# A change to a kernel

A Trainium2 kernel in raw Bass. Each change is traced through the code before it is run; then its result is given, and at the end why.

## The inputs

From the reference program:

~~~python
D_MODEL = 1024
BATCH = 1
SEQ = 512
DEPTH = 1
DEC_BATCH = 8
DEC_SEQ = 16
PAST_LEN = 256
CHUNK = 64
Q_BLOCK = 128
MLSTM_WIDTH = D_MODEL // 2
DIFF_WIDTH = D_MODEL - MLSTM_WIDTH
MLSTM_V_DIM = 128
MLSTM_QK_DIM = MLSTM_V_DIM // 2
N_MLSTM_HEADS = MLSTM_WIDTH // MLSTM_V_DIM
DIFF_V_DIM = 128
DIFF_QK_DIM = DIFF_V_DIM // 2
N_DIFF_HEADS = DIFF_WIDTH // DIFF_V_DIM
ROPE_DIM = DIFF_QK_DIM // 4
ROPE_THETA = 500000.0
D_FF = 2816
N_ADA = 9
NORM_EPS = 1e-6
PROJ_SIZES = (N_MLSTM_HEADS * MLSTM_QK_DIM, N_MLSTM_HEADS * MLSTM_QK_DIM, N_MLSTM_HEADS * MLSTM_V_DIM,
              MLSTM_WIDTH, N_MLSTM_HEADS, N_MLSTM_HEADS,
              N_DIFF_HEADS * 2 * DIFF_QK_DIM, N_DIFF_HEADS * 2 * DIFF_QK_DIM, N_DIFF_HEADS * DIFF_V_DIM)
kernel_name = 'hybrid_mlstm_diffattn_streaming_step'
_drawn_inputs = setup_inputs
def setup_inputs(seed: int = 0) -> dict:
    key = jax.random.key(seed)
    ks = jax.random.split(key, 24)
    f32 = jnp.float32
    def nrm(k, shape, s):
        return jax.random.normal(k, shape, f32) * s
    return {
        'x_prompt': nrm(ks[0], (BATCH, SEQ, D_MODEL), 1.0),
        'x_sample': nrm(ks[1], (DEC_BATCH, DEC_SEQ, D_MODEL), 1.0),
        'cache_k': nrm(ks[2], (DEPTH, DEC_BATCH, PAST_LEN, N_DIFF_HEADS, 2 * DIFF_QK_DIM), 1.0),
        'cache_v': nrm(ks[3], (DEPTH, DEC_BATCH, PAST_LEN, N_DIFF_HEADS, DIFF_V_DIM), 1.0),
        'state_C': nrm(ks[4], (DEPTH, DEC_BATCH, N_MLSTM_HEADS, MLSTM_V_DIM, MLSTM_QK_DIM), 0.3),
        'state_n': nrm(ks[5], (DEPTH, DEC_BATCH, N_MLSTM_HEADS, MLSTM_QK_DIM), 1.0),
        'state_m': nrm(ks[6], (DEPTH, DEC_BATCH, N_MLSTM_HEADS), 0.5),
        'c_prompt': nrm(ks[7], (BATCH, D_MODEL), 1.0),
        'c_sample': nrm(ks[8], (DEC_BATCH, D_MODEL), 1.0),
        'w_ada': nrm(ks[9], (DEPTH, D_MODEL, N_ADA * D_MODEL), D_MODEL ** -0.5),
        'b_ada': nrm(ks[10], (DEPTH, N_ADA * D_MODEL), 0.01),
        'g_norm': 1.0 + nrm(ks[11], (DEPTH, 6, D_MODEL), 0.05),
        'w_ffn1_in': nrm(ks[12], (DEPTH, D_MODEL, 2 * D_FF), D_MODEL ** -0.5),
        'w_ffn1_out': nrm(ks[13], (DEPTH, D_FF, D_MODEL), D_FF ** -0.5),
        'w_in': nrm(ks[14], (DEPTH, D_MODEL, PROJ_WIDTH), D_MODEL ** -0.5),
        'b_igate': nrm(ks[15], (DEPTH, N_MLSTM_HEADS), 0.1),
        'b_fgate': jnp.linspace(3.0, 6.0, N_MLSTM_HEADS, dtype=f32)[None, :] + nrm(ks[16], (DEPTH, N_MLSTM_HEADS), 0.1),
        'g_mlstm': 1.0 + nrm(ks[17], (DEPTH, N_MLSTM_HEADS, MLSTM_V_DIM), 0.05),
        'g_diff': 1.0 + nrm(ks[18], (DEPTH, N_DIFF_HEADS, DIFF_V_DIM), 0.05),
        'lambda_qk': nrm(ks[19], (DEPTH, 4, DIFF_QK_DIM), 0.1),
        'w_out': nrm(ks[20], (DEPTH, D_MODEL, D_MODEL), D_MODEL ** -0.5),
        'w_ffn2_in': nrm(ks[21], (DEPTH, D_MODEL, 2 * D_FF), D_MODEL ** -0.5),
        'w_ffn2_out': nrm(ks[22], (DEPTH, D_FF, D_MODEL), D_FF ** -0.5),
    }
def setup_inputs(seed=0):
    import zlib
    import numpy as np
    out = dict(_drawn_inputs(seed))
    spreads = {}
    factors = {'b_igate': 8.0, 'g_mlstm': 4.234, 'g_diff': 2.87}
    for name, (base, spread) in spreads.items():
        noise = np.random.default_rng([zlib.crc32(name.encode()), seed]).standard_normal(out[name].shape)
        drawn = base * np.exp(spread * noise) if base else spread * noise
        out[name] = __import__('jax').numpy.asarray(drawn.astype(out[name].dtype))
    for name, factor in factors.items():
        out[name] = (out[name] * factor).astype(out[name].dtype)
    return out
~~~

## The kernel

This version passes the check below. Parts that the changes do not touch are left out, as marked.

~~~python
from contextlib import ExitStack
import concourse.bass as bass
from concourse import mybir
P = 128
D = 1024
KT = D // P
SEQ, DB, DS, PAST = 512, 8, 16, 256
TOK = SEQ + DB * DS
NT = TOK // P
NTP = SEQ // P
HALF = TOK // 2
DFF = 2816
FT = DFF // P
NADA = 9
NB = 1 + DB
HM = HD = 4
DQ, DV = 64, 128
# ... lines 18 to 21 left out
UNIT = 2048
ADA_COLS = UNIT // KT
ADA_UNITS = NADA * D // ADA_COLS
ADA_FIRST = 2 * D // ADA_COLS // 2
ADA_OUT = ADA_UNITS - 2 * ADA_FIRST - FT
# ... lines 27 to 35 left out
CI, CMP, CMS, CBM = _col(P), _col(P), _col(P), _col(DB)
CSEL, CS18, CROPE = _col(P), _col(NB), _col(NT * 24)
CHEAD, CPAIR, CONE, CDELTA, CSIGN = _col(HM * P), _col(2 * P), _col(P), _col(HM * DB), _col(2)
CW = _c
# ... lines 40 to 75 left out
def from_zero(eng, turns, body):
    body(0)
    with eng.Fori(1, turns) as t:
        body(t)
# ... lines 80 to 84 left out
KB = 1024
def build(nc, i, o):
    with ExitStack() as ctx:
        base = (nc.sbuf_base + 31) // 32 * 32
        def at(name, off, shape, dt=F32):
            return nc.alloc_sbuf_tensor_at(name, shape, dt, offset=base + off)
        def sem(name):
            return ctx.enter_context(nc.semaphore(name))
        X = at("resid", 0, [P, NT, D])
# ... lines 94 to 100 stand in the diff
        CON = at("const", FIX, [P, CW])
        off = FIX + CW * 4
# ... lines 103 to 111 left out
        MODT = fixed("mod_t", [P, NADA * KT, NB])
        BT = fixed("b_ada_t", [P, NADA * KT])
# ... lines 114 to 116 left out
        CT = fixed("c_t", [P, KT, 32])
        SCA = fixed("scale_t", [P, KT, NB])
# ... lines 119 to 121 left out
        AROW = fixed("mod_rows", [P, 2, ADA_COLS])
# ... lines 123 to 132 left out
        XN = at("x_norm", 138 * KB, [P, NT, D])
# ... lines 134 to 154 left out
        DQT = at("dq_t", M0, [P, HD, TOK]); M0 += 10 * KB
        DKT = at("dk_t", M0, [P, HD, TOK]); M0 += 10 * KB
# ... lines 157 to 205 left out
        PS = ctx.enter_context(nc.psum_tensor("ps", [P, 8, 512], F32))
        ident = CON[:, CI:CI + P]
        small_landed = sem("small_landed")
        x_landed = sem("x_landed")
# ... lines 210 to 220 stand in the diff
        f_mm = [sem(f"f_mm{s}") for s in range(2)]
        f_silu = sem("f_silu")
        f_act = sem("f_act")
# ... lines 224 to 240 left out
        x_norm = sem("x_norm")
        x_tr = sem("x_tr")
        sca_ready = sem("sca_ready")
        v_p = sem("v_p")
        v_s = sem("v_s")
        h_hi = sem("h_hi")
        h_lo = sem("h_lo")
# ... lines 248 to 250 left out
        g_half = sem("g_half")
        g_free = sem("g_free")
        k_sent = [sem(f"k_sent{s}") for s in range(2)]
        g_bank = sem("g_bank")
# ... lines 255 to 338 left out
        w_ada = i["w_ada"].rearrange("l (k p) n -> p (l k) n", p=P)
# ... lines 340 to 344 left out
        x_s = i["x_sample"].rearrange("b s d -> (b s) d")
        k_cache = i["cache_k"].rearrange("l b (k p) h d -> p (l b) k (h d)", p=P)
# ... lines 347 to 354 stand in the diff
            return T[:, s, 0:4 * n].rearrange("p (k n) -> p k n", k=4)
        block = ctx.enter_context(nc.Block())
        @block.sync
        def _(sp):
            sp.dma_start(CON[:, :], i["const"]).then_inc(small_landed, 16)
            sp.dma_start(CALL[0:1, :], i["c_prompt"]).then_inc(small_landed, 16)
            sp.dma_start(CALL[1:NB, :], i["c_sample"]).then_inc(small_landed, 16)
            sp.dma_start(BG[0:NADA * KT, 0, :], i["b_ada"].rearrange("l (r p) -> (l r) p", p=P)).then_inc(small_landed, 16)
# ... lines 363 to 381 stand in the diff
                        for s in range(2):
                            n = (2 * f + half) * OUT_TURNS + t
                            sp.wait_ge(k_hi[s], 2 * n)
# ... lines 385 to 401 stand in the diff
            ffn_out_loads(0)
            def mixer_loads():
                sp.wait_ge(g_bank, 7 * NT)
# ... lines 405 to 409 left out
                sp.dma_start(NNAT[:, :, :].rearrange("b h d -> b (h d)"), i["state_n"].rearrange("l b h d -> (l b) (h d)")).then_inc(mst_landed, 16)
# ... lines 411 to 423 stand in the diff
            for g, (name, c0, n) in enumerate(GROUPS):
# ... lines 425 to 427 left out
                for s in range(2):
                    sp.wait_ge(g_hi[s], g)
                    sp.wait_ge(g_lo[s], g)
                    v = grp_view(RAW, s, n)
# ... lines 432 to 465 left out
            for s in range(2):
                sp.wait_ge(f_hi[s], 2 * FT)
                sp.wait_ge(f_lo[s], 2 * FT)
            ffn_out_loads(1)
            for t in range(NT):
                sp.wait_ge(x_new, 2 * NT + t + 1)
                dst = o["y_prompt"].rearrange("b (t p) d -> (b t) p d", p=P)[t] if t < NTP else o["y_sample"].rearrange("b s d -> (b s) d")
                sp.dma_start(dst, X[:, t, :]).then_inc(y_out, 16)
            sp.wait_ge(y_out, 16 * NT)
        @block.scalar
        def _(act):
# ... lines 477 to 480 left out
            act.activation(CT[:, :, 0:NB], PS[:, 7, 0:KT * NB].rearrange("p (k b) -> p k b", k=KT), ACT.Copy).then_inc(c_silu, 1)
            def norm_rows(p):
                for t in range(NT):
# ... lines 484 to 487 left out
                    act.activation(XN[:, t, :], X[:, t, :], ACT.Square, accum_out=SS[:, 0, t:t + 1]).then_inc(x_sq, 1)
# ... lines 489 to 491 left out
                for t in range(NT - 2, NT):
# ... lines 493 to 512 stand in the diff
                    act.activation(V[:, k % 4, 0:SEQ], PS[:, 4 + k % 2, :], ACT.Identity, bias=shift[:, k, :],
# ... lines 514 to 526 stand in the diff
                act.activation(SIL[:, :].rearrange("p (a n) -> p a n", a=2), PS[:, 0:2, 0:HALF], ACT.Silu).then_inc(f_silu, 1)
            def out_hi(s, t, n):
                act.wait_ge(k_landed[s], 16 * (n + 1))
                act.wait_ge(k_mm[s], n)
                act.activation(WH[:, 0, s * 1024:s * 1024 + 512], RAW[:, 0, s * 1024:s * 1024 + 512], ACT.Copy).then_inc(k_hi[s], 1)
                act.activation(ASTH[:, s, :], ACTT[:, bass.ds(2 * t + s, 1), :].rearrange("p a n -> p (a n)"), ACT.Copy).then_inc(k_hi[s], 1)
            def roots_table():
                act.activation(WARM[:, :], CON[:, CONE:CONE + 1], ACT.Sqrt)
            def gate_evac(r, js):
                for j in js:
                    act.wait_ge(gate_mm, 4 * r + j + 1)
                    act.activation(GATE_BUF[r][2][:, j // 2, 512 * (j % 2):512 * (j % 2) + 512], PS[:, 5 + j % 3, :], ACT.Copy).then_inc(gate_rows, 1)
# ... lines 539 to 545 left out
            def ffn_out(f):
                n0 = 2 * f * OUT_TURNS
                def turn(t, ada=False):
                    out_hi(0, t, n0 + t)
                    if isinstance(t, int) and t == 0:
# ... lines 551 to 557 stand in the diff
                gate_evac(2 * f, range(3))
                turn(ADA_OUT + 2)
                gate_evac(2 * f, [3])
                with act.Fori(ADA_OUT + 3, OUT_TURNS) as t:
                    turn(t)
# ... lines 563 to 566 left out
                with act.Fori(1, OUT_TURNS) as t:
# ... lines 568 to 570 left out
                y_squares(2 * f, 1, out_bank(f, 1))
# ... lines 572 to 587 stand in the diff
            def grp_hi(g, s):
                n = 4 * GROUPS[g][2]
                act.wait_ge(g_landed[s], 16 * (g + 2))
                act.activation(WH[:, s, 0:n], RAW[:, s, 0:n], ACT.Copy).then_inc(g_hi[s], 1)
            for s in range(2):
                act.wait_ge(k_mm[s], 2 * OUT_TURNS)
            norm(1, lambda k: grp_hi(0, k) if k < 2 else None)
            def evac(g, t, out, cols, func=ACT.Copy, scale=1.0):
                act.wait_ge(g_bank, NT * g + t + 1)
                act.activation(out, cols, func, scale=scale).then_inc(g_free, 1)
# ... lines 598 to 602 left out
            def gate_columns():
# ... lines 604 to 608 left out
                act.activation(COLA[:, :, :], PS[:, 7, 0:NT * HM].rearrange("p (t h) -> p t h", t=NT), ACT.Copy).then_inc(cols_exp, 1)
                act.activation(COLE[:, :, :, :].rearrange("p a t h -> p (a t h)"), PS[:, 7, NT * HM:4 * NT * HM], ACT.Exp).then_inc(cols_exp, 1)
            for g in range(7):
                if g < 6:
                    n = 4 * GROUPS[g + 1][2]
                    act.wait_ge(g_landed[0], 16 * (g + 3))
                    act.wait_ge(g_half, g + 1)
                    act.activation(WH[:, 0, 0:n], RAW[:, 0, 0:n], ACT.Copy).then_inc(g_hi[0], 1)
# ... lines 617 to 639 left out
                if g < 6:
                    act.wait_ge(g_landed[1], 16 * (g + 3))
                    act.wait_ge(g_bank, NT * (g + 1))
                    act.activation(WH[:, 1, 0:n], RAW[:, 1, 0:n], ACT.Copy).then_inc(g_hi[1], 1)
                if g == 1:
                    log_forget()
            for c in range(NT):
                act.wait_ge(m_arg, c + 1)
                act.activation(ARG[c % 2][:, :, :], ARG[c % 2][:, :, :], ACT.Exp).then_inc(m_exp, 1)
                for pr in {3: (0,), 4: (1, 2, 3)}.get(c, ()):
                    act.wait_ge(st_tr, pr + 1)
                    act.activation(SCT[:, pr, :, 0:DV], PS[:, 7, :].rearrange("p (h v) -> p h v", h=HM), ACT.Copy).then_inc(st_t, 1)
# ... lines 652 to 696 left out
            def keys_t(b):
# ... lines 698 to 700 left out
                act.activation(KCT[b % 2][:, :, 0:P], PS[:, 6 * (b % 2), :].rearrange("p (h t) -> p h t", h=HD), ACT.Copy).then_inc(s_kta, 1)
            def probs_t(b):
# ... lines 703 to 705 left out
                act.activation(PTS[:, 0:2, :], PS[:, 4, 0:2 * P].rearrange("p (k n) -> p k n", k=2), ACT.Copy).then_inc(s_pt, 1)
                act.activation(PTS[0:DS, 2, :], PS[0:DS, 4, 2 * P:3 * P], ACT.Copy).then_inc(s_pt, 1)
            def out_copy(b):
# ... lines 709 to 711 left out
                for h in range(HD):
                    cols = slice(h * DV, (h + 1) * DV)
# ... lines 714 to 738 left out
            for k in range(KT):
# ... lines 740 to 746 left out
                if k % 4 == 0:
                    act.activation(HTH[:, k:k + 4, SEQ:TOK], PS[:, 7, :].rearrange("p (j t) -> p j t", j=4), ACT.Copy)
                act.activation(HTH[:, k, 0:SEQ], PS[:, 5 + k % 2, :], ACT.Copy).then_inc(hh_hi, 1)
            act.wait_ge(g_half, 8)
            grp_hi(8, 0)
            gate_evac(1, range(4))
            y_squares(1, 0, lambda t: (g_bank, NT * 7 + t + 1))
            grp_hi(8, 1)
            roots_table()
# ... lines 756 to 766 stand in the diff
            residual(2)
        @block.tensor
        def _(pe):
            def mm(out, lhsT, rhs, start=True, stop=True):
                return pe.matmul(out, lhsT, rhs, start=start, stop=stop)
            pe.wait_ge(small_landed, 16 * 5)
            pe.wait_ge(c_silu, 1)
            for k in range(KT):
                q = pe.transpose(PS[:, 7, k * NB:(k + 1) * NB], CSI[:, k * P:(k + 1) * P], ident[0:NB, 0:NB])
            q.then_inc(c_tr, 1)
            pe.transpose(PS[:, 6, 0:NADA * KT], BG[0:NADA * KT, 0, :], ident[0:NADA * KT, 0:NADA * KT])
# ... lines 778 to 805 stand in the diff
                    if k < KT:
                        if k >= 2:
                            pe.wait_ge(v_p, KT * p + k - 1)
                            pe.wait_ge(v_s, KT * p + k - 1)
                        for t in range(NT):
                            dst = PS[:, 4 + k % 2, t * P:(t + 1) * P] if t < NTP else PS[:, 6 + k % 2, 0:P]
# ... lines 812 to 835 stand in the diff
                pe.wait_ge(f_lo[s], n + 1)
                pe.wait_ge(f_act if s else f_silu, n)
                for k in range(KT):
                    q = ffn_block(s, k)
                q.then_inc(f_mm[s], 1)
# ... lines 841 to 853 left out
            def ffn_out(f):
                for half in range(2):
                    n0 = (2 * f + half) * OUT_TURNS
                    def free(t):
# ... lines 858 to 861 left out
                        elif t == 2:
# ... lines 863 to 871 stand in the diff
                                out_mm(s, n).then_inc(k_mm[s], 1)
                    if half == 0:
                        if f == 0:
# ... lines 875 to 888 stand in the diff
                        turns(ADA_OUT + 2, OUT_TURNS - 1)
# ... lines 890 to 895 left out
            def gate_mms(r, js):
                pe.wait_ge(gate_bc, 2 * (r + 1))
                for j in js:
                    if j == 3:
                        pe.wait_ge(gate_rows, 4 * r + 1)
# ... lines 901 to 919 stand in the diff
                    pe.wait_ge(g_lo[half], 1)
                wh, wl = grp_view(WH, half, n), grp_view(WL, half, n)
                for t in range(NTP):
                    th, tl = (T[:, k, t * P:(t + 1) * P] for T in (HTH, HTL))
                    mm(PS[:, t, 0:n], th, wh[:, k % 4, :], k == 0, False)
                    mm(PS[:, t, 0:n], th, wl[:, k % 4, :], False, False)
                    q = mm(PS[:, t, 0:n], tl, wh[:, k % 4, :], False, k == KT - 1)
                    if k == KT - 1:
                        q.then_inc(g_bank, 1)
            norm(1, project_block)
            def project(g, s, t):
# ... lines 931 to 936 left out
                wh, wl = grp_view(WH, s, n), grp_view(WL, s, n)
# ... lines 938 to 952 left out
            def gate_transposes():
                pe.wait_ge(g_free, NT)
                for c in range(2):
                    for t in range(NT):
                        dst = PS[0:HM, 5 + c, t * P:(t + 1) * P] if t < NTP else PS[0:HM, 7, c * P:(c + 1) * P]
# ... lines 958 to 975 left out
            def segment_weights():
# ... lines 977 to 982 left out
                pe.transpose(PS[0:DB, 7, 40:44], WSR[:, 40:48], ident[0:HM, 0:HM]).then_inc(seg_mm, 1)
# ... lines 984 to 1168 left out
            def s_out(b):
# ... lines 1170 to 1175 left out
                mm(PS[:, 5, :], PTS[0:DS, 2, :], VN[b % 3][:, :], False, True).then_inc(s_o, 1)
# ... lines 1177 to 1186 left out
            def output_block(k):
# ... lines 1188 to 1191 left out
                wh, wl = grp_view(WH, half, n), grp_view(WL, half, n)
                for t in range(NT):
# ... lines 1194 to 1197 left out
                    if k == KT - 1:
                        q.then_inc(g_bank, 1)
                        if t == 0:
                            gate_mms(1, [3])
                if k == 3:
                    q.then_inc(g_half, 1)
# ... lines 1204 to 1225 left out
            for s in range(2):
                for t in range(NT):
# ... lines 1228 to 1230 left out
                    if s == 1:
                        q.then_inc(g_bank, 1)
                if s == 0:
# ... lines 1234 to 1241 stand in the diff
            ffn_out(1)
        @block.vector
        def _(dve):
            link = chain(dve, dvec)
            dve.memset(CT[:, :, NB:32], 0.0).then_inc(c_ready, 1)
            dve.wait_ge(c_tr, 2)
            dve.tensor_copy(BT[:, :], PS[:, 6, 0:NADA * KT]).then_inc(c_ready, 1)
            dve.tensor_copy(GT[:, :], PS[:, 6, P:P + 6 * KT]).then_inc(c_ready, 1)
            dve.wait_ge(c_ready, 3)
            def split_lo(dst, raw, hi):
                return dve.tensor_tensor(dst, raw, hi.bitcast(F32), ALU.subtract)
            def inverse_mean(col, squares, count, done):
                dve.wait_ge(squares, count)
                if col:
                    link(dve.tensor_tensor(SS[:, 1, :], SS[:, 1, :], SS[:, 2, :], ALU.add))
                link(dve.tensor_scalar(SS[:, col, :], SS[:, col, :], 1.0 / D, EPS, ALU.mult, ALU.add))
                dve.reciprocal(SS[:, col, :], SS[:, col, :]).then_inc(done, 1)
            def norm_rows(p):
                inverse_mean(0, x_sq, NT * (p + 1), x_ms)
                dve.wait_ge(x_rstd, p + 1)
# ... lines 1262 to 1290 stand in the diff
                        dve.wait_ge(h_lo, KT * p + k - 3)
                    link(dve.tensor_tensor(v, tr, sc, ALU.mult))
# ... lines 1293 to 1305 stand in the diff
                dve.tensor_tensor(ACTT[:, bass.ds(m, 1), :].rearrange("p m (a n) -> p (m a) n", a=2), SIL[:, :].rearrange("p (a n) -> p a n", a=2),
                                  PS[:, 2:4, 0:HALF], ALU.mult).then_inc(f_act, 1)
            def out_lo(s, t, n):
                dve.wait_ge(k_hi[s], 2 * n + 1)
                w = slice(s * 1024, s * 1024 + 512)
                split_lo(WL[:, 0, w], RAW[:, 0, w], WH[:, 0, w]).then_inc(k_lo[s], 1)
                dve.wait_ge(k_hi[s], 2 * n + 2)
                split_lo(ASTL[:, s, :], ACTT[:, bass.ds(2 * t + s, 1), :].rearrange("p a n -> p (a n)"), ASTH[:, s, :]).then_inc(k_lo[s], 1)
            def y_gated(r, half):
                for t in range(NT):
# ... lines 1316 to 1318 left out
                    cols = slice(half * 512, (half + 1) * 512)
                    dve.tensor_tensor(Y[:, t, cols], PS[:, t, :], GATE_BUF[r][2][:, t // NTP, cols], ALU.mult).then_inc(y_copied, 1)
            def gate(r):
                w = 1.0 if r == 1 else 0.5
                dve.scalar_tensor_tensor(GATE[:, :, :], mod(3 * r + 2), w, gain(2 * r + 1), ALU.mult, ALU.mult).then_inc(gate_t, 1)
            def ffn_out(f):
                n0 = 2 * f * OUT_TURNS
                def turn(t, ada=False):
# ... lines 1327 to 1338 stand in the diff
                out_lo(0, 0, n0)
                y_gated(2 * f, 0)
                out_lo(1, 0, n0)
                with dve.Fori(1, OUT_TURNS) as t:
# ... lines 1343 to 1345 left out
            def residual(r):
                inverse_mean(1, y_sq, 2 * NT * (r + 1), y_ms)
                dve.wait_ge(y_rstd, r + 1)
# ... lines 1349 to 1371 stand in the diff
                n = 4 * GROUPS[g][2]
                dve.wait_ge(g_hi[s], g + 1)
                split_lo(WL[:, s, 0:n], RAW[:, s, 0:n], WH[:, s, 0:n]).then_inc(g_lo[s], 1)
            norm(1, lambda k: grp_lo(0, k - 1) if k in (1, 2) else None)
            def rope(n):
# ... lines 1377 to 1379 left out
                tab = CON[:, CROPE + 24 * t:CROPE + 24 * t + 24].rearrange("p (x a j) -> p x a j", x=1, j=8)
                cos, nsin, sin = (tab[:, :, a, :].to_broadcast([P, 2 * HD, 8]) for a in range(3))
# ... lines 1382 to 1385 left out
                dve.tensor_tensor(x[:, :, 0:2, :], R1[:, n % 2, :, :, :], R2[:, n % 2, :, :, :], ALU.add).then_inc(rope_done, 1)
            def rope_copy(n):
                dve.wait_ge(rope_tr, n + 1)
                dst = DKT if n >= NT else DQT
                t = n % NT
                dve.tensor_copy(dst[:, :, t * P:(t + 1) * P], PS[:, 5 + n % 2, :].rearrange("p (h t) -> p h t", h=HD)).then_inc(rope_t, 1)
# ... lines 1392 to 1394 left out
            def gate_rows_in():
                dve.wait_ge(gates_tr, 1)
                dve.wait_ge(gb_landed, 16 * 3)
                dve.tensor_scalar(ROWA[:, 0:SEQ], PS[0:HM, 5, :], WSR[:, 8:9], None, ALU.add).then_inc(gates_row, 1)
                dve.tensor_scalar(ROWA[:, SEQ:TOK], PS[0:HM, 7, 0:P], WSR[:, 8:9], None, ALU.add).then_inc(gates_row, 1)
                dve.tensor_scalar(ROWB[:, 0:SEQ], PS[0:HM, 6, :], WSR[:, 9:10], None, ALU.add).then_inc(gates_row, 1)
                dve.tensor_scalar(ROWB[:, SEQ:TOK], PS[0:HM, 7, P:2 * P], WSR[:, 9:10], None, ALU.add).then_inc(gates_row, 1)
            def row_chain():
# ... lines 1403 to 1433 left out
                dve.tensor_tensor(sseg(ROWI), col(0, DB).to_broadcast([HM, DB, DS]), sseg(ROWM), ALU.subtract).then_inc(rows_ready, 1)
# ... lines 1435 to 1587 left out
            def p_combine(n):
# ... lines 1589 to 1594 left out
                dve.scalar_tensor_tensor(p0, p1, MX[:, m + 7:m + 8], p0, ALU.mult, ALU.add).then_inc(p_comb, 1)
# ... lines 1596 to 1613 left out
            for b in range(DB):
# ... lines 1615 to 1626 left out
                dve.tensor_scalar(MR[:, :], CON[:, CSEL:CSEL + P], MX[:, m + 3:m + 4], LS[:, 5:6], ALU.mult, ALU.mult).then_inc(s_mr, 1)
# ... lines 1628 to 1632 left out
            for k in range(KT):
                if k == 2:
                    heads_ms(HR[:, 1, NTP, :], 2 * NT)
                    dve.wait_ge(hd_rstd, 3)
                    for h in range(HD):
                        cols = slice(h * DV, (h + 1) * DV)
                        q = dve.scalar_tensor_tensor(HDF[:, NTP, cols], HDF[:, NTP, cols], HR[:, 1, NTP, h:h + 1], GH[:, 512 + h * DV:512 + (h + 1) * DV], ALU.mult, ALU.mult)
# ... lines 1640 to 1646 left out
            grp_lo(8, 1)
# ... lines 1648 to 1656 stand in the diff
            ffn_act(FT - 2, 2 * FT - 2)
            ffn_lo(1, 2 * FT - 1)
            out_lo(0, 0, 2 * OUT_TURNS)
            ffn_act(FT - 1, 2 * FT - 1)
# ... lines 1661 to 1665 left out
        def _(pool):
            def gate_broadcast(r):
                gp, gs, _ = GATE_BUF[r]
                pool.wait_ge(gate_t, r + 1)
                pool.tensor_copy(gp[:, :, :], GATE[:, :, 0:1].to_broadcast([P, KT, P])).then_inc(gate_bc, 1)
# ... lines 1671 to 1742 left out
def kernel(**inputs):
# ... lines 1744 to 1753 left out
    ins["const"] = nc.dram_tensor("in_const", (P, CW), F32, kind="ExternalInput").ap()
# ... lines 1755 to 1759 left out
~~~

## The check

Each version is built for the chip and then run in the instruction-level simulator with its race detector on. The run must end, and the outputs must be finite and agree with the reference within bounds. A version can fail by a data race, a semaphore race, a deadlock, NaN or inf, wrong values, a read of memory that it has not written, or a refusal by the build. The simulator fills memory that was never written with NaN and refuses most reads of bytes that still belong to an earlier tile. The race detector takes semaphore waits and drains, with what follows from them, as order. Queue order serves between TensorE's matmuls and transposes, except in the row-tile case below; on another engine it does not order a compute instruction's write after an earlier compute instruction's read, whatever the distance. It also counts as data races, when nothing orders them, two engines on one PSUM bank and 32-partition quadrant, reads included; two matmuls from different row tiles of one tiling mode into one bank and quadrant; and two Pool instructions in which different Q7 cores both read or both write the same 16 partitions, the cores being counted from each operand's start partition. A wait on an engine's compute instruction covers its earlier compute instructions. Most reads of SBUF or PSUM bytes last written under another tensor's name are refused, padding included.

## Change 1, to the kernel above

~~~diff
--- before.py
+++ after.py
@@ -94,7 +94,7 @@
         HTH = at("h_t_hi", 20 * KB, [P, KT, TOK], F32R)
         HTL = at("h_t_lo", 40 * KB, [P, KT, TOK], F32R)
         RAW = at("w_raw", 60 * KB, [P, 2, UNIT])
-        RAW_START = [at(f"w_raw_start{u}", (20 + 8 * u if u < 5 else 128 + 8 * u) * KB, [P, UNIT]) for u in range(2 * ADA_FIRST)]
+        RAW_START = [at(f"w_raw_start{u}", kb * KB, [P, UNIT]) for u, kb in enumerate((108, 116, 124, 168, 176, 184, 76, 92))]
         WH = at("w_hi", 76 * KB, [P, 2, UNIT], F32R)
         WL = at("w_lo", 92 * KB, [P, 2, UNIT], F32R)
         FIX = 193 * KB
@@ -210,11 +210,16 @@
         c_silu = sem("c_silu")
         c_tr = sem("c_tr")
         c_ready = sem("c_ready")
-        a_landed = [sem(f"a_landed{s}") for s in range(2)]
-        a_mm = [sem(f"a_mm{s}") for s in range(2)]
-        a_row = [sem(f"a_row{s}") for s in range(2)]
-        a_tr = [sem(f"a_tr{s}") for s in range(2)]
-        a_mod = [sem(f"a_mod{s}") for s in range(2)]
+        e_landed = [sem(f"e_landed{s}") for s in range(2)]
+        e_mm = sem("e_mm")
+        e_row = sem("e_row")
+        e_tr = sem("e_tr")
+        e_mod = sem("e_mod")
+        a_landed = sem("a_landed")
+        a_mm = sem("a_mm")
+        a_row = sem("a_row")
+        a_tr = sem("a_tr")
+        a_mod = sem("a_mod")
         f_landed = [sem(f"f_landed{s}") for s in range(2)]
         f_hi = [sem(f"f_hi{s}") for s in range(2)]
         f_lo = [sem(f"f_lo{s}") for s in range(2)]
@@ -347,8 +352,8 @@
         v_cache = i["cache_v"].rearrange("l b (k p) h d -> p (l b) k (h d)", p=P)
         def unit_view(flat):
             return flat.rearrange("p (k n) -> p k n", k=KT)
-        def ffn_view(T, s):
-            return T[:, 0, s * 1024:(s + 1) * 1024].rearrange("p (k n) -> p k n", k=KT)
+        def ffn_view(T, s, slot=0):
+            return T[:, slot, s * 1024:(s + 1) * 1024].rearrange("p (k n) -> p k n", k=KT)
         def out_view(T, s):
             return T[:, 0, s * 1024:s * 1024 + 512]
         def grp_view(T, s, n):
@@ -363,19 +368,22 @@
             sp.dma_start(BG[0:6 * KT, 1, :], i["g_norm"].rearrange("l g (k p) -> (l g k) p", p=P)).then_inc(small_landed, 16)
             sp.dma_start(X[:, 0:NTP, :], x_p).then_inc(x_landed, 16)
             sp.dma_start(X[:, NTP, :], x_s).then_inc(x_landed, 16)
-            def ada_load(s, unit, n):
-                sp.wait_ge(a_mm[s], n)
-                sp.dma_start(unit_view(RAW[:, s, :]), w_ada[:, :, bass.ds(unit * ADA_COLS, ADA_COLS)]).then_inc(a_landed[s], 16)
-            for unit in range(2 * ADA_FIRST):
-                s, n = unit % 2, unit // 2
-                if n:
-                    sp.wait_ge(a_landed[s], 16 * n)
-                sp.dma_start(unit_view(RAW_START[unit][:, :]), w_ada[:, :, unit * ADA_COLS:(unit + 1) * ADA_COLS]).then_inc(a_landed[s], 16)
+            def ada_load(n):
+                sp.wait_ge(a_mm, n)
+                sp.dma_start(unit_view(RAW[:, 1, :]), w_ada[:, :, bass.ds((2 * ADA_FIRST + n) * ADA_COLS, ADA_COLS)]).then_inc(a_landed, 16)
             def ffn_in_loads(f, m, n):
                 for s in range(2):
                     sp.wait_ge(f_hi[s], n)
                     sp.wait_ge(f_lo[s], n)
                     sp.dma_start(ffn_view(RAW, s), ffn_in[f][:, :, bass.ds(m * P + s * DFF, P)]).then_inc(f_landed[s], 16)
+            for n in range(ADA_FIRST):
+                for s in range(2):
+                    if n:
+                        sp.wait_ge(e_landed[s], 16 * n)
+                    unit = n + ADA_FIRST * s
+                    sp.dma_start(unit_view(RAW_START[2 * n + s][:, :]), w_ada[:, :, unit * ADA_COLS:(unit + 1) * ADA_COLS]).then_inc(e_landed[s], 16)
+                if n == 0:
+                    ffn_in_loads(0, 0, 0)
             def ffn_out_loads(f):
                 for half in range(2):
                     def turn(t, ada=False):
@@ -385,17 +393,17 @@
                             sp.wait_ge(k_lo[s], 2 * n)
                             sp.dma_start(out_view(RAW, s), ffn_out[f][bass.ds((2 * t + s) * P, P), half * 512:(half + 1) * 512]).then_inc(k_landed[s], 16)
                             if ada and s == 0:
-                                ada_load(1, 2 * ADA_FIRST + FT + t, ADA_FIRST + FT + t)
+                                ada_load(FT + t)
                     if f == 0 and half == 0:
                         from_zero(sp, ADA_OUT, lambda t: turn(t, True))
                         with sp.Fori(ADA_OUT, OUT_TURNS) as t:
                             turn(t)
                     else:
                         from_zero(sp, OUT_TURNS, turn)
-            def turn(m):
+            ada_load(0)
+            with sp.Fori(1, FT) as m:
                 ffn_in_loads(0, m, m)
-                ada_load(1, 2 * ADA_FIRST + m, ADA_FIRST + m)
-            from_zero(sp, FT, turn)
+                ada_load(m)
             for s in range(2):
                 sp.wait_ge(f_hi[s], FT)
                 sp.wait_ge(f_lo[s], FT)
@@ -411,13 +419,13 @@
                 sp.wait_ge(n_mm, 1)
                 sp.dma_start(GH[:, 0:512], i["g_mlstm"].rearrange("l h v -> l (h v)").to_broadcast([P, 512])).then_inc(g_lam_landed, 16)
                 sp.dma_start(GH[:, 512:1024], i["g_diff"].rearrange("l h v -> l (h v)").to_broadcast([P, 512])).then_inc(g_lam_landed, 16)
-            sp.wait_ge(a_mod[1], ADA_FIRST + FT + ADA_OUT)
+            sp.wait_ge(a_mod, FT + ADA_OUT)
             sp.dma_start(LAM[:, :, :].rearrange("p a d -> p (a d)"), i["lambda_qk"].rearrange("l a d -> l (a d)").to_broadcast([P, 4 * DQ])).then_inc(g_lam_landed, 16)
             with nc.allow_non_contiguous_dma(reason="a few numbers"):
                 sp.dma_start(WSR[:, 0:DB], i["state_m"].rearrange("l b h -> (l h) b")).then_inc(gb_landed, 16)
                 sp.dma_start(WSR[:, 8:9], i["b_igate"].rearrange("l h -> h l")).then_inc(gb_landed, 16)
                 sp.dma_start(WSR[:, 9:10], i["b_fgate"].rearrange("l h -> h l")).then_inc(gb_landed, 16)
-            sp.wait_ge(a_mm[1], ADA_FIRST + FT + ADA_OUT)
+            sp.wait_ge(a_mm, FT + ADA_OUT)
             for s in range(2):
                 sp.wait_ge(k_hi[s], 4 * OUT_TURNS)
                 sp.wait_ge(k_lo[s], 4 * OUT_TURNS)
@@ -493,20 +501,27 @@
                     act.activation(XN[:, t, :], X[:, t, :], ACT.Copy, scale=RS[:, 0, t:t + 1]).then_inc(x_norm, 1)
             act.wait_ge(c_tr, 2)
             norm_rows(0)
-            def ada_row(s, n):
-                act.wait_ge(a_mm[s], n + 1)
-                act.wait_ge(a_tr[s], n)
-                act.activation(AROW[:, s, :], PS[:, 4 + s, 0:ADA_COLS], ACT.Copy).then_inc(a_row[s], 1)
-            for unit in range(2 * ADA_FIRST):
-                ada_row(unit % 2, unit // 2)
+            def ada_row(n):
+                act.wait_ge(a_mm, n + 1)
+                act.wait_ge(a_tr, n)
+                act.activation(AROW[:, 1, :], PS[:, 5, 0:ADA_COLS], ACT.Copy).then_inc(a_row, 1)
             def norm(p, between=None):
-                act.wait_ge(sca_ready, p + 1)
+                if p:
+                    act.wait_ge(sca_ready, ADA_FIRST + p)
                 def hi(k):
                     act.wait_ge(v_s, KT * p + k + 1)
                     act.wait_ge(v_p, KT * p + k + 1)
                     act.activation(HTH[:, k, :], V[:, k % 4, :], ACT.Copy).then_inc(h_hi, 1)
                 shift = MODT[:, 3 * p * KT:(3 * p + 1) * KT, 0:1]
                 for k in range(KT):
+                    in_pairs = p == 0 and k % 2 == 0
+                    if in_pairs:
+                        if k:
+                            hi(k - 1)
+                        act.wait_ge(e_mm, k // 2 + 1)
+                        act.wait_ge(e_tr, k // 2)
+                        act.activation(AROW[:, :, :].rearrange("p s n -> p (s n)"), PS[:, 7, :], ACT.Copy).then_inc(e_row, 1)
+                        act.wait_ge(sca_ready, k // 2 + 1)
                     act.wait_ge(x_tr, KT * p + k + 1)
                     if k >= 4:
                         act.wait_ge(h_lo, KT * p + k - 3)
@@ -514,13 +529,13 @@
                                    scale=SCA[:, k, 0:1]).then_inc(v_p, 1)
                     if between:
                         between(k)
-                    if k >= 1:
+                    if k >= 1 and not in_pairs:
                         hi(k - 1)
                 hi(KT - 1)
-            def ffn_hi(s, n):
+            def ffn_hi(s, n, slot=0):
                 act.wait_ge(f_landed[s], 16 * (n + 1))
-                act.wait_ge(f_mm[s], n)
-                act.activation(WH[:, 0, s * 1024:(s + 1) * 1024], RAW[:, 0, s * 1024:(s + 1) * 1024], ACT.Copy).then_inc(f_hi[s], 1)
+                w = slice(s * 1024, (s + 1) * 1024)
+                act.activation(WH[:, slot, w], RAW[:, 0, w], ACT.Copy).then_inc(f_hi[s], 1)
             def ffn_silu(n):
                 act.wait_ge(f_mm[0], n + 1)
                 act.wait_ge(f_act, n)
@@ -551,7 +566,7 @@
                         act.wait_ge(f_mm[1], (f + 1) * FT)
                     out_hi(1, t, n0 + t)
                     if ada:
-                        ada_row(1, ADA_FIRST + FT + t)
+                        ada_row(FT + t)
                 from_zero(act, ADA_OUT, lambda t: turn(t, f == 0))
                 turn(ADA_OUT)
                 turn(ADA_OUT + 1)
@@ -572,16 +587,19 @@
             def residual(r):
                 act.wait_ge(y_ms, r + 1)
                 act.activation(RS[:, 1, :], SS[:, 1, :], ACT.Sqrt).then_inc(y_rstd, 1)
+            norm(0, lambda k: ffn_hi(k, 0, 1) if k < 2 else None)
+            act.wait_ge(e_mm, ADA_FIRST)
             for s in range(2):
-                act.wait_ge(a_mm[s], ADA_FIRST)
-            norm(0, lambda k: ffn_hi(k, 0) if k < 2 else None)
-            def turn(m):
-                if not isinstance(m, int):
-                    for s in range(2):
-                        ffn_hi(s, m)
+                ffn_hi(s, 1)
+            for m in range(2):
                 ffn_silu(m)
-                ada_row(1, ADA_FIRST + m)
-            from_zero(act, FT, turn)
+                ada_row(m)
+            with act.Fori(2, FT) as m:
+                for s in range(2):
+                    act.wait_ge(f_mm[s], m)
+                    ffn_hi(s, m)
+                ffn_silu(m)
+                ada_row(m)
             ffn_out(0)
             residual(0)
             norm_rows(1)
@@ -756,11 +774,15 @@
             y_squares(1, 1, lambda t: (g_bank, NT * 8 + t + 1))
             residual(1)
             norm_rows(2)
-            act.wait_ge(g_half, 9)
-            norm(2, lambda k: ffn_hi(k, FT) if k < 2 else None)
-            ffn_silu(FT)
-            with act.Fori(FT + 1, 2 * FT) as n:
+            act.wait_ge(g_bank, NT * 9)
+            norm(2, lambda k: ffn_hi(k, FT, 1) if k < 2 else None)
+            for s in range(2):
+                ffn_hi(s, FT + 1)
+            for n in range(2):
+                ffn_silu(FT + n)
+            with act.Fori(FT + 2, 2 * FT) as n:
                 for s in range(2):
+                    act.wait_ge(f_mm[s], n)
                     ffn_hi(s, n)
                 ffn_silu(n)
             ffn_out(1)
@@ -778,28 +800,20 @@
             pe.transpose(PS[:, 6, P:P + 6 * KT], BG[0:6 * KT, 1, :], ident[0:6 * KT, 0:6 * KT]).then_inc(c_tr, 1)
             pe.wait_ge(c_silu, 2)
             pe.wait_ge(c_ready, 3)
-            def ada_mm(s, n, raw=None):
-                pe.wait_ge(a_landed[s], 16 * (n + 1))
-                pe.wait_ge(a_row[s], n)
-                w = unit_view(RAW[:, s, :] if raw is None else raw)
+            def ada_strips(dst, w):
                 for k in range(KT):
-                    strip = slice(32 * (k % 4), 32 * (k % 4) + 32)
-                    q = mm(PS[strip, 4 + s, 0:ADA_COLS], CT[:, k, :], w[:, k, :], k < 4, k >= 4)
-                q.then_inc(a_mm[s], 1)
-            def ada_tr(s, n):
-                pe.wait_ge(a_row[s], n + 1)
-                pe.wait_ge(a_mod[s], n)
+                    q = mm(dst(slice(32 * (k % 4), 32 * (k % 4) + 32)), CT[:, k, :], w[:, k, :], k < 4, k >= 4)
+                return q
+            def ada_mm(n):
+                pe.wait_ge(a_landed, 16 * (n + 1))
+                pe.wait_ge(a_row, n)
+                ada_strips(lambda strip: PS[strip, 5, 0:ADA_COLS], unit_view(RAW[:, 1, :])).then_inc(a_mm, 1)
+            def ada_tr(n):
+                pe.wait_ge(a_row, n + 1)
+                pe.wait_ge(a_mod, n)
                 for j in range(2):
-                    q = mm(PS[:, 6 + s, j * NB:(j + 1) * NB], AROW[:, s, j * P:(j + 1) * P], CON[:, CS18:CS18 + NB])
-                q.then_inc(a_tr[s], 1)
-            for unit in range(2 * ADA_FIRST + 2):
-                if unit < 2 * ADA_FIRST:
-                    ada_mm(unit % 2, unit // 2, RAW_START[unit][:, :])
-                if unit >= 2:
-                    ada_tr(unit % 2, unit // 2 - 1)
-            for s in range(2):
-                pe.wait_ge(a_row[s], ADA_FIRST)
-                pe.wait_ge(a_mod[s], ADA_FIRST)
+                    q = mm(PS[:, 7, j * NB:(j + 1) * NB], AROW[:, 1, j * P:(j + 1) * P], CON[:, CS18:CS18 + NB])
+                q.then_inc(a_tr, 1)
             def norm(p, product):
                 pe.wait_ge(x_norm, NT * (p + 1))
                 for k in range(KT + 3):
@@ -812,24 +826,53 @@
                             q = pe.transpose(dst, XN[:, t, k * P:(k + 1) * P], ident)
                         q.then_inc(x_tr, 1)
                     if k >= 3:
-                        pe.wait_ge(h_hi, KT * p + k - 2)
-                        pe.wait_ge(h_lo, KT * p + k - 2)
                         product(k - 3)
-            def ffn_block(s, k):
-                wh, wl = ffn_view(WH, s), ffn_view(WL, s)
+            def first_norm(product):
+                for n in range(ADA_FIRST + 1):
+                    if n < ADA_FIRST:
+                        pe.wait_ge(e_mod, 2 * n)
+                        for s in range(2):
+                            pe.wait_ge(e_landed[s], 16 * (n + 1))
+                            q = ada_strips(lambda strip: PS[strip, 7, s * ADA_COLS:(s + 1) * ADA_COLS], unit_view(RAW_START[2 * n + s][:, :]))
+                        q.then_inc(e_mm, 1)
+                    if n:
+                        product(2 * n - 2)
+                    if n < ADA_FIRST:
+                        pe.wait_ge(e_row, n + 1)
+                        for s in range(2):
+                            for j in range(2):
+                                q = mm(PS[:, 7, (2 * s + j) * NB:(2 * s + j + 1) * NB], AROW[:, s, j * P:(j + 1) * P], CON[:, CS18:CS18 + NB])
+                        q.then_inc(e_tr, 1)
+                        if n == 0:
+                            pe.wait_ge(x_norm, NT)
+                        pe.wait_ge(v_p, 2 * n)
+                        pe.wait_ge(v_s, 2 * n)
+                        for k in (2 * n, 2 * n + 1):
+                            pe.transpose(PS[:, 6, (k % 2) * P:(k % 2 + 1) * P], XN[:, NTP, k * P:(k + 1) * P], ident)
+                        for k in (2 * n, 2 * n + 1):
+                            for t in range(NTP):
+                                q = pe.transpose(PS[:, 4 + k % 2, t * P:(t + 1) * P], XN[:, t, k * P:(k + 1) * P], ident)
+                            q.then_inc(x_tr, 1)
+                    if n:
+                        product(2 * n - 1)
+            def ffn_block(s, k, slot=0):
+                wh, wl = ffn_view(WH, s, slot), ffn_view(WL, s, slot)
                 for w, h, first, last in ((wh, HTH, True, False), (wh, HTL, False, False), (wl, HTH, False, True)):
                     for a in range(2):
                         q = mm(PS[:, 2 * s + a, 0:HALF], w[:, k, :], h[:, k, a * HALF:(a + 1) * HALF],
                                k == 0 and first, k == KT - 1 and last)
                 return q
-            def ffn_first(n):
+            def ffn_first(p, n):
                 def product(k):
-                    if k == 0:
-                        pe.wait_ge(f_hi[0], n + 1)
-                        pe.wait_ge(f_lo[0], n + 1)
-                    q = ffn_block(0, k)
-                    if k == KT - 1:
-                        q.then_inc(f_mm[0], 1)
+                    pe.wait_ge(h_hi, KT * p + k + 1)
+                    pe.wait_ge(h_lo, KT * p + k + 1)
+                    for s in range(2):
+                        if k == 0:
+                            pe.wait_ge(f_hi[s], n + 1)
+                            pe.wait_ge(f_lo[s], n + 1)
+                        q = ffn_block(s, k, 1)
+                        if k == KT - 1:
+                            q.then_inc(f_mm[s], 1)
                 return product
             def ffn_mm(s, n):
                 pe.wait_ge(f_hi[s], n + 1)
@@ -863,9 +906,9 @@
                             pe.wait_ge(f_act, (f + 1) * FT)
                     def with_ada(n, start=False):
                         out_mm(0, n, start=start, before=free if start else None).then_inc(k_mm[0], 1)
-                        ada_mm(1, ADA_FIRST + FT + n)
+                        ada_mm(FT + n)
                         out_mm(1, n).then_inc(k_mm[1], 1)
-                        ada_tr(1, ADA_FIRST + FT + n)
+                        ada_tr(FT + n)
                     def turns(first, end):
                         with pe.Fori(n0 + first, n0 + end) as n:
                             for s in range(2):
@@ -875,14 +918,14 @@
                             with_ada(0, True)
                             with pe.Fori(1, ADA_OUT) as n:
                                 with_ada(n)
-                            pe.wait_ge(a_row[1], ADA_FIRST + FT + ADA_OUT)
+                            pe.wait_ge(a_row, FT + ADA_OUT)
                         else:
                             out_mm(0, n0, start=True, before=free).then_inc(k_mm[0], 1)
                             out_mm(1, n0).then_inc(k_mm[1], 1)
                             turns(1, ADA_OUT)
                         turns(ADA_OUT, ADA_OUT + 1)
                         if f == 0:
-                            pe.wait_ge(a_mod[1], ADA_FIRST + FT + ADA_OUT)
+                            pe.wait_ge(a_mod, FT + ADA_OUT)
                         gate_mms(2 * f, range(3))
                         turns(ADA_OUT + 1, ADA_OUT + 2)
                         gate_mms(2 * f, [3])
@@ -901,19 +944,20 @@
                     for k in range(4):
                         q = pe.transpose(PS[:, 5 + j % 3, k * P:(k + 1) * P], GATE_BUF[r][j // 2][:, 4 * (j % 2) + k, :], ident)
                     q.then_inc(gate_mm, 1)
-            norm(0, ffn_first(0))
-            def rest_of_turn(m):
-                ada_mm(1, ADA_FIRST + m)
-                ffn_mm(1, m)
-                ada_tr(1, ADA_FIRST + m)
-            rest_of_turn(0)
+            first_norm(ffn_first(0, 0))
+            ada_mm(0)
+            ada_tr(0)
             with pe.Fori(1, FT) as m:
                 ffn_mm(0, m)
-                rest_of_turn(m)
+                ada_mm(m)
+                ffn_mm(1, m)
+                ada_tr(m)
             ffn_out(0)
             pe.wait_ge(gate_rows, 4)
             pe.wait_ge(y_copied, 2 * NT)
             def project_block(k):
+                pe.wait_ge(h_hi, KT + k + 1)
+                pe.wait_ge(h_lo, KT + k + 1)
                 half, n = k // 4, GROUPS[0][2]
                 if k % 4 == 0:
                     pe.wait_ge(g_hi[half], 1)
@@ -1234,8 +1278,8 @@
                     q.then_inc(g_half, 1)
             pe.wait_ge(y_copied, 4 * NT)
             pe.wait_ge(f_silu, FT)
-            norm(2, ffn_first(FT))
-            ffn_mm(1, FT)
+            pe.wait_ge(f_act, FT)
+            norm(2, ffn_first(2, FT))
             with pe.Fori(FT + 1, 2 * FT) as n:
                 ffn_mm(0, n)
                 ffn_mm(1, n)
@@ -1262,29 +1306,40 @@
                 for t in range(NT - 2):
                     dve.tensor_scalar(XN[:, t, :], X[:, t, :], RS[:, 0, t:t + 1], None, ALU.mult).then_inc(x_norm, 1)
             norm_rows(0)
-            def ada_mod(s, unit, n):
-                dve.wait_ge(a_tr[s], n + 1)
-                dve.tensor_tensor(MODT[:, bass.ds(2 * unit, 2), :], PS[:, 6 + s, 0:2 * NB].rearrange("p (j b) -> p j b", j=2),
-                                  BT[:, bass.ds(2 * unit, 2)].rearrange("p (j b) -> p j b", b=1).to_broadcast([P, 2, NB]), ALU.add).then_inc(a_mod[s], 1)
-            for unit in range(2 * ADA_FIRST):
-                ada_mod(unit % 2, unit, unit // 2)
+            def add_bias(unit, cols):
+                return dve.tensor_tensor(MODT[:, bass.ds(2 * unit, 2), :], cols.rearrange("p (j b) -> p j b", j=2),
+                                         BT[:, bass.ds(2 * unit, 2)].rearrange("p (j b) -> p j b", b=1).to_broadcast([P, 2, NB]), ALU.add)
+            def ada_mod(n):
+                dve.wait_ge(a_tr, n + 1)
+                add_bias(2 * ADA_FIRST + n, PS[:, 7, 0:2 * NB]).then_inc(a_mod, 1)
             def gain(g):
                 return GT[:, g * KT:(g + 1) * KT].rearrange("p (k b) -> p k b", b=1).to_broadcast([P, KT, NB])
             def mod(j):
                 return MODT[:, j * KT:(j + 1) * KT, :]
-            def mods_known(units0, units1):
-                dve.wait_ge(a_mod[0], units0)
-                dve.wait_ge(a_mod[1], units1)
             def norm(p, between=None):
-                dve.scalar_tensor_tensor(SCA[:, :, :], mod(3 * p + 1), 1.0, gain(2 * p), ALU.add, ALU.mult).then_inc(sca_ready, 1)
-                dve.wait_ge(sca_ready, p + 1)
+                if p:
+                    dve.scalar_tensor_tensor(SCA[:, :, :], mod(3 * p + 1), 1.0, gain(2 * p), ALU.add, ALU.mult).then_inc(sca_ready, 1)
+                    dve.wait_ge(sca_ready, ADA_FIRST + p)
                 def lo(k):
                     dve.wait_ge(h_hi, KT * p + k + 1)
                     split_lo(HTL[:, k, :], V[:, k % 4, :], HTH[:, k, :]).then_inc(h_lo, 1)
+                def pair_known(n):
+                    two = slice(2 * n, 2 * n + 2)
+                    dve.wait_ge(e_tr, n + 1)
+                    for s in range(2):
+                        add_bias(n + ADA_FIRST * s, PS[:, 7, 2 * s * NB:2 * (s + 1) * NB]).then_inc(e_mod, 1)
+                    dve.wait_ge(e_mod, 2 * (n + 1))
+                    dve.scalar_tensor_tensor(SCA[:, two, :], mod(1)[:, two, :], 1.0, gain(0)[:, two, :], ALU.add, ALU.mult).then_inc(sca_ready, 1)
+                    dve.wait_ge(sca_ready, n + 1)
                 for k in range(KT):
+                    in_pairs = p == 0 and k % 2 == 0
+                    if in_pairs:
+                        if k:
+                            lo(k - 1)
+                        pair_known(k // 2)
                     dve.wait_ge(x_tr, KT * p + k + 1)
                     v = V[:, k % 4, SEQ:TOK].rearrange("p (b s) -> p b s", b=DB)
-                    tr = PS[:, 6 + k % 2, 0:P].rearrange("p (b s) -> p b s", b=DB)
+                    tr = (PS[:, 6, (k % 2) * P:(k % 2 + 1) * P] if p == 0 else PS[:, 6 + k % 2, 0:P]).rearrange("p (b s) -> p b s", b=DB)
                     sc = SCA[:, k, 1:NB].rearrange("p (b s) -> p b s", s=1).to_broadcast([P, DB, DS])
                     sh = mod(3 * p)[:, k, 1:NB].rearrange("p (b s) -> p b s", s=1).to_broadcast([P, DB, DS])
                     if k >= 4:
@@ -1293,13 +1348,13 @@
                     dve.tensor_tensor(v, v, sh, ALU.add).then_inc(v_s, 1)
                     if between:
                         between(k)
-                    if k >= 1:
+                    if k >= 1 and not in_pairs:
                         lo(k - 1)
                 lo(KT - 1)
-            def ffn_lo(s, n):
+            def ffn_lo(s, n, slot=0):
                 dve.wait_ge(f_hi[s], n + 1)
                 w = slice(s * 1024, (s + 1) * 1024)
-                split_lo(WL[:, 0, w], RAW[:, 0, w], WH[:, 0, w]).then_inc(f_lo[s], 1)
+                split_lo(WL[:, slot, w], RAW[:, 0, w], WH[:, slot, w]).then_inc(f_lo[s], 1)
             def ffn_act(m, n):
                 dve.wait_ge(f_mm[1], n + 1)
                 dve.wait_ge(f_silu, n + 1)
@@ -1327,12 +1382,12 @@
                     if not (isinstance(t, int) and t == 0):
                         out_lo(0, t, n0 + t)
                     if ada:
-                        ada_mod(1, 2 * ADA_FIRST + FT - 1 + t, ADA_FIRST + FT - 1 + t)
+                        ada_mod(FT - 1 + t)
                     out_lo(1, t, n0 + t)
                 from_zero(dve, ADA_OUT, lambda t: turn(t, f == 0))
                 turn(ADA_OUT)
                 if f == 0:
-                    ada_mod(1, ADA_UNITS - 1, ADA_FIRST + FT + ADA_OUT - 1)
+                    ada_mod(FT + ADA_OUT - 1)
                 with dve.Fori(ADA_OUT + 1, OUT_TURNS) as t:
                     turn(t)
                 n0 += OUT_TURNS
@@ -1349,23 +1404,30 @@
                 dve.wait_ge(y_copied, 2 * NT * (r + 1))
                 for t in range(NT):
                     dve.scalar_tensor_tensor(X[:, t, :], Y[:, t, :], RS[:, 1, t:t + 1], X[:, t, :], ALU.mult, ALU.add).then_inc(x_new, 1)
-            mods_known(ADA_FIRST, ADA_FIRST)
-            norm(0, lambda k: ffn_lo(k - 1, 0) if k in (1, 2) else None)
-            ffn_lo(0, 1)
-            with dve.Fori(1, FT - 1) as m:
+            def first_weights(k):
+                if k == 1:
+                    for s in range(2):
+                        ffn_lo(s, 0, 1)
+            norm(0, first_weights)
+            for s in range(2):
+                ffn_lo(s, 1)
+            ffn_act(0, 0)
+            ada_mod(0)
+            ffn_lo(0, 2)
+            with dve.Fori(2, FT - 1) as m:
                 ffn_act(m - 1, m - 1)
                 ffn_lo(1, m)
-                ada_mod(1, 2 * ADA_FIRST - 1 + m, ADA_FIRST - 1 + m)
+                ada_mod(m - 1)
                 ffn_lo(0, m + 1)
             ffn_act(FT - 2, FT - 2)
             ffn_lo(1, FT - 1)
-            ada_mod(1, 2 * ADA_FIRST + FT - 2, ADA_FIRST + FT - 2)
+            ada_mod(FT - 2)
             out_lo(0, 0, 0)
             ffn_act(FT - 1, FT - 1)
-            mods_known(ADA_FIRST, ADA_FIRST + FT - 1)
+            dve.wait_ge(a_mod, FT - 1)
             gate(0)
             ffn_out(0)
-            mods_known(ADA_FIRST, ADA_FIRST + FT + ADA_OUT)
+            dve.wait_ge(a_mod, FT + ADA_OUT)
             residual(0)
             norm_rows(1)
             def grp_lo(g, s):
@@ -1648,9 +1710,12 @@
             y_gated(1, 1)
             residual(1)
             norm_rows(2)
-            norm(2, lambda k: ffn_lo(k - 1, FT) if k in (1, 2) else None)
-            ffn_lo(0, FT + 1)
-            with dve.Fori(1, FT - 1) as m:
+            norm(2, lambda k: ffn_lo(k - 1, FT, 1) if k in (1, 2) else None)
+            for s in range(2):
+                ffn_lo(s, FT + 1)
+            ffn_act(0, FT)
+            ffn_lo(0, FT + 2)
+            with dve.Fori(2, FT - 1) as m:
                 ffn_act(m - 1, FT + m - 1)
                 ffn_lo(1, FT + m)
                 ffn_lo(0, FT + m + 1)
~~~

### Trace

1. The diff, in order.
- RAW_START moves to 108, 116, 124, 168, 176, 184, 76 and 92 KB.
- The `a_*[2]` semaphores become `e_*` (first eight units) and scalar `a_*` (the other 28).
- `ffn_view` gains a slot.
- SP interleaves the e-loads with the first FFN load, and `ada_load(n)` uses RAW slot 1.
- ACT copies all of bank 7 once per pair. `ffn_hi` loses its `f_mm` wait and gains a slot.
- PE gets `first_norm`: strips in bank 7, sample transposes in bank 6, prompt transposes in 4 and 5, products in 0 to 3. `ffn_first` does both halves.
- DVE gets `pair_known`, a reordered first FFN loop and slot arguments.
- Norm 2 uses slot 1 for its first weights, after `g_bank` instead of `g_half`.

2. Constants: KT=8, ADA_COLS=256, ADA_UNITS=36, ADA_FIRST=4, FT=22, ADA_OUT=36-8-22=6, NT=5. `a_*` counts therefore end at 28, and `ada_mod(27)` adds unit 35, the last.

3. Space. Each RAW_START is 8 KB. WH is 76–92 and WL 92–108, so units 6 and 7 cover slot 0 of each, while `ffn_hi(k, 0, 1)` writes slot 1 at 84–92 and `ffn_lo(s, 0, 1)` writes 100–108. No overlap there. XN is 138–158, RAW 60–76, and FIX starts at 193. Do CALL, CSI, BG or V lie in 108–132? Their offsets are left out, so nothing is concluded.

4. Is WH slot 0 overwritten while PE reads RAW_START[6]? ACT's `act.wait_ge(e_mm, ADA_FIRST)` precedes `ffn_hi(s, 1)`. DVE's WL slot 0 write waits for `f_hi[s]` 2, which follows that wait. Ordered.

5. Loads: `e_landed[s]` has one DMA in flight, since the next issue waits for 16n and PE waits for 16(n+1). The Trainium skill, on DMA, says only the full count shows that data landed, and this wait is for the full count. Index 2n+s agrees on SP and PE; the units are n and n+4.

6. Bank 7, n=0. Its earlier contents, the CT transposes, are read by ACT before `c_silu` 2, on which PE waits. PE then writes four 32-partition strips at columns 0:256 and 256:512. The Trainium skill's PSUM page says a starting matmul clears bits over the bank in its quadrant; s=0 has finished accumulating when s=1 starts, so its data stay. All 128 partitions and 512 columns are written before `e_mm` 1. ACT copies to AROW and raises `e_row` 1; PE then writes columns 0:36; `e_tr` 1 lets DVE read 0:18 and 18:36. The (2s+j)*NB layout matches `2 * s * NB`. DVE raises `e_mod` twice, and at n=1 PE waits for 2n=2. Every change of engine on this bank has a wait.

7. AROW reuse: the next ACT copy waits for `e_tr` k//2, hence after PE's reads. MODT: n=0 fills rows 0,1 and 8,9; `mod(1)[:, two]` reads rows 8,9 after `dve.wait_ge(e_mod, 2 * (n + 1))`. ACT uses shift and SCA only after `sca_ready` n+1. Four increments come from the pairs, and norms 1 and 2 make 5 and 6, as `ADA_FIRST + p` expects.

8. Bank 6: both sample transposes precede either `x_tr` increment. When DVE sees `x_tr` 1 and reads bank 6, is PE still writing that bank? Its later writes go to banks 4 and 5, and a wait on the last transpose of bank 4 covers the earlier bank 6 ones. The next pair waits for `v_p` and `v_s` 2n, so both readers are done. BT and GT were read from bank 6 before `c_ready` 3.

9. Deadlock in the first norm.
- Pair 0: ACT does k=0, `ffn_hi(0,0,1)`, k=1, `ffn_hi(1,0,1)`, `hi(0)`, then `hi(1)`, and only then waits for `e_mm` 2. DVE at k=1 does both `ffn_lo`, then `lo(0)`, `lo(1)`, then waits for `e_tr` 2.
- PE n=1 needs `e_mod` 2 (available), raises `e_mm` 2, then product(0) needs `h_hi` 1, `h_lo` 1 and the weights, all produced before those waits. It then waits for `e_row` 2, which ACT gives after `hi(1)`.
- Transposes need `v_p`/`v_s` 2. Product(1) needs `h_lo` 2, given before `pair_known(1)`.
- n=4 runs only products 6 and 7; those need `hi(6)` at k=7 and `hi(7)` after the loop. No cycle.
V reuse at k=4 waits for `h_lo` 1, which itself follows `h_hi` 1 and the reads.

10. Entry to the ADA stream: `ada_mm(0)` writes bank 5, last read by ACT at k=7. Product(7) waits for `h_hi` 8, which lies after that read. `ada_tr(0)` writes bank 7, whose last DVE read precedes `h_lo` 8. ACT's `ada_row(0)` waits for `a_mm` 1, later on PE than the last AROW read under `e_tr` 4.

11. FFN loop. Slot 1 serves m=0 and slot 0 the rest, so `ffn_hi(s, 1)` needs no `f_mm` wait. At m=2 ACT waits for `f_mm[s]` 2, so the m=1 matmuls are done. DVE writes WL only after `f_hi`, inheriting that order. DVE low parts for half 0: 0, 1, 2, then 3..21; half 1: 0, 1, 2..20, then 21. Products: 0, 1..19, 20, 21. `ada_mod`: 0, 1..19, 20, then 21..27 in `ffn_out`. Nothing missing or doubled.

12. Progress: `ffn_lo(0,2)` needs ACT's m=2, which needs `f_mm[0]` 2 from PE m=1; that needs `f_lo[0]` 2 and `f_silu` 1, both earlier. ACT's `ada_row(1)` needs `a_tr` 1 and `a_mm` 2, and `ada_load(1)` waits only for `a_mm` 1. A middle trip m=10: `ffn_lo(0,11)` follows `ada_mod(9)`, which needs `a_tr` 10 from PE m=9; ACT m=11 follows `ada_row(10)`, and PE m=10 already has `f_lo[0]` 11. It advances.

13. `out_hi(0,0,0)` overwrites half 0 of WH after ACT's silu(21) saw `f_mm[0]` 22; half 1 keeps the printed `f_mm[1]` wait. Gate banks wait for `a_row` and `a_mod` 28.

14. Norms 1 and 2: the `h_hi`/`h_lo` waits leave `norm` but return in `project_block` (KT+k+1) and in `product`, with equal values. `g_bank` reaches 35+5+5=45=NT*9, so both W slots are free before slot 1 is written. PE's `f_silu` and `f_act` FT hold from the first FFN. The second FFN's list is complete: half 0 reaches FT+21, half 1 likewise through `ffn_lo(1, 2 * FT - 1)`. `ffn_hi(s, FT + 1)` needs only the load freed by `f_hi`/`f_lo` FT+1.

15. Weighing: no printed line leaves an access unordered or a wait unmet. The riskiest new access is bank 7, shared by three engines; `pe.wait_ge(e_mod, 2 * n)` with `e_row` closes it. What remains open is the unseen placement of small early tensors against 108–132 KB. The forecast is that it passes.

Verdict before the run: it passes the check (chance of passing: 83 in 100).

### Result

The version passed the check. It also gave the right result on a Trainium2 chip.

## Why change 1 passed

A near version deadlocked:

~~~text
DeadlockException: Deadlock detected!
simulate(): machine quiescent with 45 timeline(s) still parked — deadlock:
  core 0 I-1864: parked on SemWait { wait: SyncWait { sync_type: semaphore, id: 121, ant_name: Some("f_lo1"), wait_mode: sem_ge_imm, wait_value: Some(1), wait_reg: None }, receive_overhead_ns: 29 }
  core 0 I-5403: parked on SemWait { wait: SyncWait { sync_type: semaphore, id: 109, ant_name: Some("e_tr"), wait_mode: sem_ge_imm, wait_value: Some(2), wait_reg: None }, receive_overhead_ns: 7 }
[cut]
~~~

From that version to this one:

~~~diff
--- before.py
+++ after.py
@@ -1405,5 +1405,9 @@
                 for t in range(NT):
                     dve.scalar_tensor_tensor(X[:, t, :], Y[:, t, :], RS[:, 1, t:t + 1], X[:, t, :], ALU.mult, ALU.add).then_inc(x_new, 1)
-            norm(0, lambda k: ffn_lo(k - 1, 0, 1) if k in (1, 2) else None)
+            def first_weights(k):
+                if k == 1:
+                    for s in range(2):
+                        ffn_lo(s, 0, 1)
+            norm(0, first_weights)
             for s in range(2):
                 ffn_lo(s, 1)
~~~

The order of DVE's work in the first norm was the easiest thing to break. In `first_norm`, PE at n=1 calls `product(0)` before its second `e_tr` increment. Since `ffn_first` now computes both halves, `product(0)` waits for `f_lo[0]` 1 and `f_lo[1]` 1. DVE at k=2 does `lo(1)` and then `pair_known(1)`, which waits for `e_tr` 2. Both low parts must therefore be issued before k=2, and `if k == 1:` with `for s in range(2):` and `ffn_lo(s, 0, 1)` does that.

The near version's lambda issued `ffn_lo(k - 1, 0, 1)` for k in (1, 2), so half 1 came at k=2, behind `pair_known(1)`. Its message shows I-1864 parked on `f_lo1` at 1 and I-5403 parked on `e_tr` at 2. These are likely PE in `product(0)` and DVE in `pair_known(1)`, each holding the increment the other needs.

The deciding rule comes from the code, with the message agreeing: an increment placed after a blocked wait on the same engine's stream is never issued.

The trace in hindsight. The forecast was right. Step 9 decided it: DVE "at k=1 does both `ffn_lo`", so `product(0)` has its weights before `e_tr` 2 is awaited. The last step instead called bank 7 the riskiest; the near run shows instead a semaphore cycle between the weights' low parts and `e_tr`, and step 9 had closed it.

Step 3 is false where it says "units 6 and 7 cover slot 0 of each": list entries 6 and 7 hold ada units 3 and 7, as 2n+s with n=3 gives. The overlap argument stands.

The doubt in step 3 about small tensors in 108–132 KB rested on left-out lines; the simulator's pass and the correct chip result found no fault there.

To carry over. When a product is widened to consume both weight halves inside an interleaved loop, check that every increment it waits for is issued, on the producing engine, before that engine's wait for something the product's engine signals only afterwards.
